# A change to a kernel

A Trainium2 kernel in Tile. Each change is traced through the code before it is run; then its result is given, and at the end why.

## The inputs

From the reference program:

~~~python
D_MODEL = 1024
BATCH = 1
SEQ = 512
DEPTH = 2
GRID_W = 64
CTX_LEN = 256
N_MOD = 6
EPS = 1e-6
D_CONV = 512
CONV_K = 31
ATT_HEADS = 8
ATT_KV_HEADS = 2
ATT_HD = 64
ATT_GROUPS = ATT_HEADS // ATT_KV_HEADS
ROPE_THETA = 10000.0
Q_BLOCK = 128
RET_HEADS = 8
RET_DK = 64
RET_DV = 64
RET_CHUNK = 128
D_FF = 2816
FFN_K = 3
N_BRANCH = 3
IN_SIZES = (2 * D_CONV, ATT_HEADS * ATT_HD, ATT_KV_HEADS * ATT_HD, ATT_KV_HEADS * ATT_HD,
            RET_HEADS * RET_DK, RET_HEADS * RET_DK, RET_HEADS * RET_DV, RET_HEADS * RET_DV,
            N_BRANCH * D_MODEL)
IN_COLS = sum(IN_SIZES)
IN_SPLITS = tuple(sum(IN_SIZES[:i + 1]) for i in range(len(IN_SIZES) - 1))
kernel_name = "hybrid_conv_gqa_retention_dit_block"
~~~

The reference program's inputs, by name, type and shape:

~~~text
x: float32 [1, 512, 1024]
c: float32 [1, 1024]
ctx: float32 [1, 256, 1024]
c_ctx: float32 [1024]
w_ada: float32 [2, 1024, 6144]
b_ada: float32 [2, 6144]
norm1_g: float32 [2, 1024]
w_in: float32 [2, 1024, 6912]
b_in: float32 [2, 6912]
conv_dw_w: float32 [2, 31, 512]
conv_dw_b: float32 [2, 512]
conv_ln_g: float32 [2, 512]
conv_ln_b: float32 [2, 512]
q_norm_g: float32 [2, 64]
k_norm_g: float32 [2, 64]
ret_decay_logit: float32 [2, 2, 8]
ret_gn_g: float32 [2, 512]
w_pa: float32 [2, 512, 1024]
w_pb: float32 [2, 512, 1024]
w_pc: float32 [2, 512, 1024]
w_out: float32 [2, 1024, 1024]
norm2_g: float32 [2, 1024]
w_up: float32 [2, 1024, 5632]
ffn_dw_w: float32 [2, 3, 2816]
ffn_dw_b: float32 [2, 2816]
w_down: float32 [2, 2816, 1024]
final_norm_g: float32 [1024]
~~~

## The kernel

This version passes the check below. Parts that the changes do not touch are left out, as marked.

~~~python
from contextlib import ExitStack, contextmanager
import numpy as np
import concourse.bass as bass
import concourse.tile as tile
from concourse import mybir
F32 = mybir.dt.float32
F32R = mybir.dt.float32r
AF = mybir.ActivationFunctionType
ALU = mybir.AluOpType
AX = mybir.AxisListType
PSUM = bass.MemoryType.PSUM
P = 128
D = 1024
KC = D // P
SEQ = 512
CTX = 256
TALL = SEQ + CTX
DEPTH = 2
EPS = 1e-6
CONV_K = 31
DFF = 2816
NFF = DFF // P
SUB = 1024
NUP = 74
NSUB = 140
START = ((0, 256, 2), (256, 256, 0), (512, 256, 4), (768, 256, 0))
ND = 4
RAWB, RAWS = 2, 6
WB = 4
NSLOT = 45
# ... lines 31 to 37 stand in the diff
FIRST = (1, 2)
RSPLIT = (2, 3)
EARLY = 6
FILL = 5
PEP, DVP, LATE = (4,), (2, 3), (5,)
NADA = 24 + 8 * len(PEP)
ROWS = 1552
V_BIN, V_N1, V_N2, V_CW, V_CB, V_LG, V_LB, V_GN, V_FW, V_FB, V_ADA, V_N = (
    0, 54, 62, 70, 194, 198, 202, 206, 210, 276, 298, 346)
R_Q, R_KV, R_RV, R_QG, R_QGP, R_KG, R_KGP, R_DEC = 0, 512, 768, 1280, 1344, 1408, 1472, 1536
C_ID, C_FOLD, C_BLK, C_MF, C_MB = 0, 128, 256, 384, 512
ALL = [(0, SEQ), (SEQ, CTX)]
LAT = [(0, SEQ)]
HALF = TALL // 2
EVEN = [(0, HALF), (HALF, HALF)]
Q = 4 * P
def even(segs):
    return EVEN if len(segs) > 1 else segs
def kinds(pts):
    for pt, o, c in pts:
        a = max(0, min(c, SEQ - o))
        if a:
            yield pt[:, :a], o, a
        if a < c:
            yield pt[:, a:c], o + a, c - a
def spans(segs):
# ... lines 64 to 70 stand in the diff
    first = range(UPFIRST)
    out = [(n, c) for c in first for n in ("11", "12")] + [(n, c) for n in ("S2", "S1", "S3") for c in first]
    for c in range(UPFIRST - 1):
        out += [("22", c), ("S4", c)]
    for c in range(UPFIRST, NFF):
        out += [("11", c), ("22", c - 1), ("S4", c - 1)]
        if c in CUTAT:
            out.append((CUTAT[c],))
        out += [("12", c), ("S2", c), ("S1", c), ("S3", c)]
    return out + [("22", NFF - 1), ("S4", NFF - 1)]
def up_blocks(c, row, half):
    return [(("w_up", 0, (4 * half + j) * P, row * DFF + c * P), P) for j in range(4)]
def parts(segs):
    if len(segs) > 1:
        return [[s] for s in segs]
    n = segs[0][1] // 2
    return [[(0, n)], [(n, n)]]
class Stream:
    def __init__(self, k, dram):
        self.k, self.dram = k, dram
        self.items, self.units, self.need, self.blocks = [], [0], [], []
        self.ab, self.de = {}, {}
        def load():
            self.blocks.append([])
            return len(self.blocks) - 1
        def tiles(n):
            for _ in range(n):
                self.items.append(load())
                self.units.append(self.units[-1] + 2)
                self.need.append(len(self.blocks))
        tiles(NUP)
        for x in up_order():
# ... lines 103 to 107 left out
            if name == "11":
                self.ab[c] = load()
                self.blocks[-1] = up_blocks(c, 0, 0) + up_blocks(c, 0, 1)
            elif name == "S2":
                self.de[c] = load()
# ... lines 113 to 117 left out
        self.limit = self.total = len(self.items)
        self.raw, self.s1 = {}, {}
# ... lines 120 to 123 left out
        self.off = SUB
        self.kept = None
        self.tag = 0
    def issue(self, upto):
        while self.issued < min(upto, self.need[self.limit - 1]):
            i = self.issued
            t = self.k.raw_pool.tile([P, SUB], F32, tag="raw", name=f"raw{i}")
            self.k.nc.sync.dma_start(t, self.dram[i])
            self.raw[i] = t
            self.issued += 1
    def operand(self, name, c):
        nc = self.k.nc
        a, b = (self.raw[self.ab[c]][:, o:o + Q] for o in (0, Q))
        add = lambda out, x, y: nc.vector.tensor_tensor(out, x, y, op=ALU.add)
# ... lines 138 to 141 left out
        if name == "S4":
            add(b, a, b)
            return b
        d, e = (self.raw[self.de[c]][:, o:o + Q] for o in (0, Q))
        if name == "22":
            return d
        if name == "S2":
# ... lines 149 to 153 left out
        return self.s1.pop(c) if name == "S1" else e
    def prepare(self, base):
        nc, pool = self.k.nc, self.k.wpool
        base = max(base, 0)
        while self.done < self.limit and self.units[self.done + 1] - self.units[base] <= 2 * WB:
# ... lines 159 to 161 left out
            if isinstance(x, tuple):
                r = self.operand(*x)
                t = pool.tile([P, SUB], F32R, tag=("whi", "wlo")[self.tag], name=f"wop{i}")
                self.tag = 1 - self.tag
                hi, lo = t[:, :Q], t[:, Q:]
            else:
                r = self.raw.pop(x)
                hi = pool.tile([P, SUB], F32R, tag="whi", name=f"whi{i}")
                lo = pool.tile([P, SUB], F32R, tag="wlo", name=f"wlo{i}")
            nc.scalar.activation(hi, r, AF.Copy)
# ... lines 172 to 175 left out
    def keep(self, cols):
        self.kept = self.cur + (self.off + cols > SUB)
# ... lines 178 to 180 left out
    def step(self, held=0):
        self.split.pop(self.cur, None)
# ... lines 183 to 185 left out
    def next(self, key, cols, held=0):
        if self.off + cols > SUB:
            self.step(held)
        hi, lo = self.split[self.cur]
        o = self.off
        self.off += cols
        self.blocks[self.items[self.cur]].append((key, cols))
        return hi[:, o:o + cols], lo[:, o:o + cols]
    def next_operand(self, *x):
        self.step()
        self.off = SUB
        assert self.items[self.cur] == x
        return self.split[self.cur]
class Side:
    def __init__(self, gen, rate):
        self.gen, self.rate = gen, rate
        self.credit = 0.0
        self.alive = True
    def step(self):
        try:
            return next(self.gen)
# ... lines 207 to 209 left out
    def feed(self, us):
        self.credit += us * self.rate
        while self.alive and self.credit > 0:
# ... lines 213 to 217 left out
    def finish(self):
        while self.alive:
            self.step()
class Kern:
    def __init__(self, ctx, tc, io):
        self.tc, self.nc, self.io = tc, tc.nc, io
# ... lines 224 to 226 left out
        self.cpool = ep(tc.tile_pool(name="consts", bufs=1))
        self.raw_pool = ep(tc.tile_pool(name="raw", bufs=RAWS))
# ... lines 229 to 234 left out
    def nm(self, s):
        self.n += 1
        return f"{s}_{self.n}"
# ... lines 238 to 245 left out
    def mm(self, out, w, x, start, stop):
# ... lines 247 to 269 left out
        self.sides = [s for s in self.sides if s.alive]
    def side(self, gen, rate=1.0):
        s = Side(gen, rate)
        self.sides.append(s)
        return s
    def finish(self, *ss):
        for s in ss:
            s.finish()
        self.sides = [s for s in self.sides if s.alive]
    def blocks(self, key, n):
        return [self.W.next(key(k), P) for k in range(n)]
    def chunk(self, pts, w, x, k, n):
        (wh, wl), (xh, xl) = w, x
        for i, (w, x) in enumerate(((wh, xh), (wh, xl), (wl, xh))):
            for pt, o, c in pts:
                self.mm(pt, w, x[:, o:o + c], k == 0 and i == 0, k == n - 1 and i == 2)
    def dense(self, key, xs, segs, ws=None, bank=None):
        pts = [((bank or self.dps)()[:, :c], o, c) for o, c in segs]
        n = len(xs)
        for k in range(n):
# ... lines 290 to 296 stand in the diff
                evac(m, pts)
            self.tick(self.cost)
        for m in range(lead, KC - hold):
# ... lines 300 to 305 stand in the diff
            for k in range(n):
                ws[-1].append(self.W.next(key(m, k), P))
                if k == 0:
                    tiles.append(self.W.cur)
        tiles.append(self.W.cur + (self.W.off == SUB))
        gen = None
        halves = parts(segs)
        for i, hs in enumerate(halves):
            for j, m in enumerate(range(KC - hold, KC)):
                evac(m, self.dense(None, xs, hs, ws[j]))
                if i == len(halves) - 1:
                    ws[j] = None
                    self.W.release(tiles[j + 1])
                if gen:
                    for _ in range(1 + KC // hold):
                        next(gen, None)
                self.tick(self.cost)
            if gen:
                for _ in gen:
                    pass
            gen = norm(hs)
        self.W.release()
        return gen
    def pair(self, banks, ws, xs, segs, mid=None):
        n = len(xs)
        for k in range(n):
            if k == FILL and mid:
                next(mid, None)
            for pts, w in zip(banks, ws):
                part = [(pt[:, a - o:a - o + b], a, b) for pt, o, c in pts for a, b in segs if o <= a < o + c]
                self.chunk(part, w[k], xs[k], k, n)
        self.cost = len(ws) * n * 3 * sum(c for _, c in segs) * 0.000425
    def group(self, keys, xs, segs):
        self.W.keep(P)
        ws = [self.blocks(key, len(xs)) for key in keys]
        banks = [[(self.dps()[:, :c], o, c) for o, c in segs] for _ in keys]
        self.pair(banks, ws, xs, segs)
        self.W.release()
        return banks
    def win(self, m, segs):
        l = self.l
        return self.dense(lambda k: ("w_in", l, k * P, m * P), self.h, even(segs))
    def split(self, t, width, name):
        nc = self.nc
        hi, lo = self.S(name + "h", F32R), self.S(name + "l", F32R)
        nc.scalar.activation(hi[:, :width], t[:, :width], AF.Copy)
        nc.vector.tensor_tensor(lo[:, :width], t[:, :width], hi[:, :width].bitcast(F32), op=ALU.subtract)
        return hi, lo
    def setup(self):
        nc, io, cp = self.nc, self.io, self.cpool
# ... lines 356 to 360 left out
        nc.gpsimd.dma_start(cv, io["cvec"])
        nc.gpsimd.dma_start(self.cst, io["cst"])
        self.fg = cp.tile([P, KC], F32, name="fg")
        self.vecs, self.hbin, self.hln, self.mod, self.coef = [], [], [], [], []
        for l in range(DEPTH):
            v = cp.tile([P, V_N], F32, name=f"vec{l}")
            if l == 0:
                nc.gpsimd.dma_start(v, io["vecs"][l])
# ... lines 369 to 383 left out
    def setup2(self):
        nc, cp = self.nc, self.cpool
        nc.sync.dma_start(self.fg, self.io["fg"])
        nc.sync.dma_start(self.vecs[1], self.io["vecs"][1])
# ... lines 388 to 398 left out
    def ada_load(self, l, pc, c0, w, slots=False):
        size, end = (TALL if slots else SUB), KC * w
        for a in range(0, end, size):
            i = len(self.ada_blocks)
            b = min(a + size, end)
            if slots:
                raw = self.S("adar")
            else:
                raw = self.raw_pool.tile([P, SUB], F32, tag="raw", name=f"rawa{i}")
            self.nc.sync.dma_start(raw[:, :b - a], self.io["wada"][i][:, :b - a])
            self.ada_blocks.append((l, pc * D + c0, w, a, b))
            yield raw, a, b
    def ada_part(self, l, pc, c0, w, raws=None):
        nc = self.nc
        v, mod = self.vecs[l], self.mod[l]
        pt = self.ps()
        for raw, a, b in raws or self.ada_load(l, pc, c0, w):
            o = a
            while o < b:
                kc, c = divmod(o, w)
                q, m = kc % 4, min(w - c, b - o)
                self.mm(pt[32 * q:32 * q + 32, c:c + m], self.cc[:, kc, :], raw[:, o - a:o - a + m], kc < 4, kc >= 4)
# ... lines 421 to 424 left out
        b0 = 8 * pc + c0 // P
# ... lines 426 to 431 left out
        self.mm(pf, self.fold, g, True, True)
# ... lines 433 to 438 left out
        self.coefs(l, pc, c0 // P, n, 2)
        yield 0.7
    def coefs(self, l, pc, a, n, nv):
        nc = self.nc
        v, cf = self.vecs[l], self.coef[l]
        m = self.mod[l][:, 8 * pc + a:8 * pc + a + n, :nv]
        if pc in (1, 4):
            o, vo = (0, V_N1) if pc == 1 else (KC, V_N2)
            gv = v[:, vo + a:vo + a + n].rearrange("p (c o) -> p c o", o=1)
            d = cf[:, o + a:o + a + n, :nv]
            nc.vector.tensor_scalar(d, m, 1.0, -0.5, op0=ALU.add, op1=ALU.mult)
            nc.vector.tensor_tensor(d, d, gv.to_broadcast([P, n, nv]), op=ALU.mult)
        elif pc == 2:
            nc.vector.tensor_scalar(cf[:, 2 * KC + a:2 * KC + a + n, :nv], m, 0.5, None, op0=ALU.mult)
    def ada(self, l, pieces):
        for pc in pieces:
            for c0 in (0, 512):
                yield from self.ada_part(l, pc, c0, 512)
    def ada_rows(self, l, pieces):
        nc = self.nc
        v = self.vecs[l]
        if self.crow is None:
            self.crow = [self.S("crow") for _ in range(3)]
            for t, o, w in zip(self.crow, (0, TALL, 2 * TALL), (TALL, TALL, 512)):
                nc.gpsimd.dma_start(t[:, :w], self.io["crow"][:, o:o + w])
                th = self.S("crowt")
                nc.scalar.activation(th[:, :w], t[:, :w], AF.Tanh, scale=0.5)
                nc.vector.tensor_scalar(th[:, :w], th[:, :w], 0.5, 0.5, op0=ALU.mult, op1=ALU.add)
                nc.vector.tensor_tensor(t[:, :w], t[:, :w], th[:, :w], op=ALU.mult)
# ... lines 468 to 479 stand in the diff
                        nc.vector.scalar_tensor_tensor(out, raw[:, a:b], 1.0, t[:, o:o + b - a], op0=ALU.mult,
                                                       op1=ALU.mult, accum_out=acc[:, c, j, h:h + 1])
                    yield 1.3
            m = self.mod[l][:, 8 * pc:8 * pc + 8, :nv]
            bias = v[:, V_ADA + 8 * pc:V_ADA + 8 * pc + 8].rearrange("p (c o) -> p c o", o=1)
            nc.vector.tensor_tensor(m, acc[:, :, :nv, 0], acc[:, :, :nv, 1], op=ALU.add)
            nc.vector.tensor_tensor(m, m, bias.to_broadcast([P, KC, nv]), op=ALU.add)
            self.coefs(l, pc, 0, KC, nv)
            yield 0.5
    def ada_late(self, l, parts):
        for x in parts:
            yield from self.ada_rows(l, x)
            l += 1
        self.crow = None
    def rstd2(self, pts, name, y=None):
        nc = self.nc
        y, t = y or self.S(name), self.S(name + "t")
        for pt, o, c in pts:
            nc.scalar.activation(y[:, o:o + c], pt, AF.Abs_reciprocal_sqrt, bias=self.eps[:, 0:1])
        for pt, o, c in pts:
# ... lines 500 to 504 left out
    def sq_add(self, m, x, segs, last=False):
# ... lines 506 to 517 left out
    def sq_rstd(self, segs, y):
        pts = []
        for o, c in segs:
            pt = self.ps()
            sqs = [self.sq] if self.sq2 is None else [self.sq, self.sq2]
            for i, t in enumerate(sqs):
                self.mm(pt[:, :c], self.ones, t[:, o:o + c], i == 0, i == len(sqs) - 1)
# ... lines 525 to 527 left out
    def norm(self, l, which, xs, out):
        r = self.S("rstd")
        def gen(segs):
# ... lines 531 to 540 left out
        return gen
    def split_tokens(self, l, xs, ops):
        nc = self.nc
        r = self.S("rstd")
        raw = {}
        def block(name, i, half, k0, segs):
            cf, sh = self.coef[l], self.mod[l]
            t = raw[name, i] = self.S("b")
            for e in range(2):
                k = k0 + 2 * i + e
                for o, c in spans(segs):
                    j, d = o // SEQ, slice(e * HALF + o - half, e * HALF + o - half + c)
                    nc.vector.scalar_tensor_tensor(t[:, d], xs[k][:, o:o + c], cf[:, KC + k, j:j + 1], r[:, o:o + c],
                                                   op0=ALU.mult, op1=ALU.mult)
                    nc.scalar.activation(t[:, d], t[:, d], AF.Identity, bias=sh[:, 24 + k, j:j + 1])
        def parts(name, t, i):
            ops.setdefault(name, [None, None])[i] = self.split(t, TALL, "h")
        def gen(segs):
            half = segs[0][0]
            self.sq_rstd(segs, r)
            yield
            if not half:
                for name, k0 in (("11", 0), ("12", 4)):
                    for i in range(2):
                        block(name, i, half, k0, segs)
                        yield
                        parts(name, raw[name, i], i)
                        yield
                return
            t3, t2 = [None, None], [None, None]
# ... lines 571 to 600 stand in the diff
        cf = self.coef[l][:, which * KC + k, :]
        t = self.S("ht")
        for o, c in segs:
            s, j = slice(o, o + c), o // SEQ
            self.nc.vector.scalar_tensor_tensor(t[:, s], x[:, s], cf[:, j:j + 1], r[:, s], op0=ALU.mult, op1=ALU.mult)
        return t
    def modulated2(self, l, t, which, k, segs, out):
        nc = self.nc
        sh = self.mod[l][:, (0 if which == 0 else 24) + k, :]
        hi, lo = out
        for o, c in segs:
            s, j = slice(o, o + c), o // SEQ
            nc.scalar.activation(hi[:, s], t[:, s], AF.Identity, bias=sh[:, j:j + 1])
        for o, c in segs:
            s, j = slice(o, o + c), o // SEQ
            self.last_lo = nc.vector.scalar_tensor_tensor(lo[:, s], t[:, s], sh[:, j:j + 1], hi[:, s].bitcast(F32),
                                                          op0=ALU.add, op1=ALU.subtract)
    def gate_from(self, pts, m):
        t = self.S("sg")
        for pt, o, c in pts:
# ... lines 621 to 625 left out
        for pt, o, c in pts:
# ... lines 627 to 631 left out
    def conv_gen(self, us, segs):
# ... lines 633 to 636 left out
        for c in range(4):
            while us[c] is None:
# ... lines 639 to 657 left out
            elif c == 1:
# ... lines 659 to 662 left out
        for o, n in segs:
            pt = self.ps()
            self.mm(pt[:, :n], self.ones5, tot[:, o:o + n], True, True)
# ... lines 666 to 680 left out
        for o, n in segs:
            pt = self.ps()
            self.mm(pt[:, :n], self.ones5, sq[:, o:o + n], True, True)
# ... lines 684 to 697 left out
    def row_vectors(self, l):
        nc, io = self.nc, self.io
        self.rows = self.cpool.tile([P, ROWS - R_QG], F32, tag="rows", name=self.nm("rows"))
        q = nc.gpsimd if l else nc.sync
        q.dma_start(self.rows, io["rows"][l][:, R_QG:])
        full, self.rows = self.rows, _Off(self.rows, R_QG)
        self.brow1, self.brow2 = self.S("brow1"), self.S("brow2")
        q.dma_start(self.brow1, io["rows"][l][:, 0:768])
        q.dma_start(self.brow2[:, :512], io["rows"][l][:, 768:1280])
# ... lines 707 to 771 left out
    def ret_gen(self, p, rk, rq, sg, ctxq):
# ... lines 773 to 796 left out
        scs = [self.S("rsc") for _ in range(2)]
        lasts = []
        for a, n in ((0, 4), (4, 2))[:1 + ctxq]:
            pts = [self.ps() for _ in range(2)]
            with self.pe_order():
                for t in range(n):
                    for hh, pt in enumerate(pts):
                        r = slice(64 * hh, 64 * hh + 64)
                        self.mm(pt[:, tile(t)], rk[r, tile(a + t)], rq[r, tile(a + t)], t == 0, t == n - 1)
            for hh, (sc, pt) in enumerate(zip(scs, pts)):
# ... lines 807 to 815 left out
        with self.pe_order(last_k):
            for part in order:
                st = self.ps()
                sts.append(st)
                for j, (k, i, t) in enumerate(part):
                    self.mm(st[:, tile(j)], k[:, tile(i)], self.rv[t][:, 2 * p * 64:2 * p * 64 + P], j == 0,
# ... lines 822 to 828 left out
        for j in range(1, 5):
            for d, x in enumerate((F, B)):
# ... lines 831 to 839 left out
        pc = self.ps() if ctxq else None
        with self.pe_order(*lasts):
            for t in range(nq):
                out, j = (po, t) if t < 4 else (pc, t - 4)
                for hh, sc in enumerate(scs):
                    self.mm(out[64 * hh:64 * hh + 64, tile(j)], self.rv[t][:, heads(hh)], sc[:, tile(t)], j == 0, False)
            for t in range(4):
                self.mm(po[:, tile(t)], F[:, tile(1 + t)], qf[:, tile(t)], False, False)
                self.mm(po[:, tile(t)], B[:, tile(4 - t)], qb[:, tile(t)], False, t == 3)
            if ctxq:
                self.mm(pc[:, tile(1)], F[:, tile(0)], qf[:, tile(5)], False, False)
                self.mm(pc[:, tile(0)], B[:, tile(0)], qb[:, tile(4)], False, True)
        yield 2.9 + 0.8 * ctxq
        segs = ALL if ctxq else LAT
# ... lines 854 to 860 left out
        outs = [(po, 0, SEQ)] + ([(pc[:, :CTX], SEQ, CTX)] if ctxq else [])
        for pt, o, c in outs:
# ... lines 863 to 865 left out
        for o, c in segs:
            pt = self.ps()
            self.mm(pt[:, :c], self.blk, o2[:, o:o + c], True, True)
# ... lines 869 to 875 left out
        for pt, o, c in outs:
# ... lines 877 to 880 left out
    def rv_unit(self, u):
        nc = self.nc
        for tt, pt in self.tm(self.wcols(2816 + 256 * u), 6):
# ... lines 884 to 887 left out
            nc.vector.tensor_reduce(m, d3, axis=AX.X, op=ALU.add)
# ... lines 889 to 891 left out
    def tm(self, wb, nt):
        for tt in range(nt):
            pt = self.dps()
            ts = slice(tt * P, tt * P + P)
            for k in range(KC):
                xh, xl = self.h[k]
                wh, wl = wb[k]
                for i, (x, w) in enumerate(((xh, wh), (xl, wh), (xh, wl))):
                    self.mm(pt[:, :256], x[:, ts], w, k == 0 and i == 0, k == KC - 1 and i == 2)
            yield tt, pt[:, :256]
            self.tick(2.65)
    def tm_chunks(self, wb, tiles, mid=None):
        n = len(tiles)
        banks = [self.dps() for _ in range((n + 1) // 2)]
        out = [(t, banks[j // 2][:, 256 * (j % 2):256 * (j % 2) + 256]) for j, t in enumerate(tiles)]
        for k in range(KC):
            if k == FILL and mid:
                next(mid, None)
            wh, wl = wb[k]
            for j, (t, pt) in enumerate(out):
                xh, xl = (a[:, t * P:t * P + P] for a in self.h[k])
                for i, (x, w) in enumerate(((xh, wh), (xl, wh), (xh, wl))):
                    self.mm(pt, x, w, k == 0 and i == 0 and j % 2 == 0,
                            k == KC - 1 and i == 2 and (j % 2 == 1 or j == n - 1))
        return out
    def start(self):
        nc = self.nc
        ada, xs = {}, []
        total = self.W.limit
        for k in range(KC):
            xs.append(self.S("x"))
            nc.sync.dma_start(xs[k], self.io["xt"][k])
        for c0, w, n in START:
            for pc in (1, 0):
                ada[pc, c0] = list(self.ada_load(0, pc, c0, w, True))
            self.W.limit = n
            self.W.issue(n)
# ... lines 929 to 931 left out
        self.W.limit = total
        return out
    def first_products(self, xs, ada):
        nc = self.nc
        n = TALL // P
        pieces = {c0: [self.ada_part(0, pc, c0, w, ada[pc, c0]) for pc in (1, 0)] for c0, w, _ in START}
        def go(stage, c0):
            for part in pieces[c0]:
                for _ in range(len(ada[1, c0]) + 1 if stage == 0 else 1):
                    next(part)
        def products(k, units=(0, 1)):
            for u in units:
                wh, wl = wb[u][k % 4]
                for t in range(n):
                    pt = banks[u][t // 2][:, 256 * (t % 2):256 * (t % 2) + 256]
                    xh, xl = (a[:, t * P:t * P + P] for a in self.h[k])
                    for i, (x, y) in enumerate(((xh, wh), (xl, wh), (xh, wl))):
                        self.mm(pt, x, y, k == 0 and i == 0 and t % 2 == 0, k == KC - 1 and i == 2 and t % 2 == 1)
        def weights(c):
            self.W.limit = 2 * c + 2
            return [[self.W.next(("w_in", 0, k * P, col), 256) for k in range(4 * c, 4 * c + 4)] for col in (1536, 1024)]
# ... lines 953 to 1002 left out
    def wcols(self, c0):
        return [self.W.next(("w_in", self.l, k * P, c0), 256, k // 4) for k in range(KC)]
    def rope_tables(self, q):
        nc = self.nc
        base = self.S("rope")
        q.dma_start(base[:, :512], self.io["rope"])
# ... lines 1009 to 1021 left out
    def qk_post(self, raw, nh, t0, nt, tab, dst, scale=None, rs=None):
# ... lines 1023 to 1026 left out
        nc.scalar.activation(sq[:, :w], raw[:, :w], AF.Square)
        ss, y0, t = self.sm(16, "qss"), self.sm(16, "qy0") if rs is None else rs, self.sm(16, "qt")
        n = nt * nh
        nc.vector.tensor_reduce(ss[:, :n], sq[:, :w].rearrange("p (a d) -> p a d", d=64), axis=AX.X, op=ALU.add)
# ... lines 1031 to 1037 left out
        for i in range(nt):
            tt = t0 + i
            q = raw[:, i * nh * 64:(i + 1) * nh * 64]
# ... lines 1041 to 1061 left out
            nc.scalar.activation(d4[:, :, 1, :], d4[:, :, 0, :], AF.Copy)
            pend.append((tt, dd))
            if len(pend) > QLAG:
                self.qk_transposes(nh, dst, *pend.pop(0))
# ... lines 1066 to 1070 left out
        pt = self.ps()
# ... lines 1072 to 1074 left out
    def kv_unit(self, prods=None):
        nc = self.nc
        kraw, self.vt = self.S("kraw"), self.S("vt")
        for tt, pt in prods or self.tm(self.wcols(1536), 6):
# ... lines 1079 to 1081 left out
        self.kk = [(self.S("kh", F32R), self.S("kl", F32R)) for _ in range(2)]
        def dst(tt, pt):
            ts = slice(tt * P, tt * P + P)
            for h, (hi, lo) in enumerate(self.kk):
                ph = pt[:, h * P:h * P + P]
                nc.scalar.activation(hi[:, ts], ph, AF.Copy)
                nc.vector.tensor_tensor(lo[:, ts], ph, hi[:, ts].bitcast(F32), op=ALU.subtract)
        return self.qk_post(kraw, 2, 0, 6, self.tabs[1], dst, 0.125)
    def q_unit(self, u, nt, prods=None):
        nc = self.nc
        raws = [self.S("qraw") for _ in range((nt + 2) // 3)]
        for tt, pt in prods or self.tm(self.wcols(1024 + 256 * u), nt):
            o = (tt % 3) * 256
            nc.vector.tensor_tensor(raws[tt // 3][:, o:o + 256], pt, self.brow1[:, 256 * u:256 * u + 256], op=ALU.add)
        qq = self.qq[u] = [self.S("qq", F32R) for _ in range((4 * nt + 5) // 6)]
        def dst(tt, pt):
            i = 0
            while i < 4:
# ... lines 1100 to 1102 left out
                nc.scalar.activation(q, ph, AF.Copy)
                nc.vector.tensor_tensor(q[64:P, :], ph[64:P, :], q[64:P, :].bitcast(F32), op=ALU.subtract)
                i += n
        def gen():
            for i, raw in enumerate(raws):
                n = min(3, nt - 3 * i)
                o = (u * 6 + 3 * i) * 4
                yield from self.qk_post(raw, 4, 3 * i, n, self.tabs[0], dst, rs=self.qrs[:, o:o + 4 * n])
        return gen()
    def att_gen(self, nt, ready):
        nc = self.nc
        out = {}
        def scores(h, tt):
# ... lines 1116 to 1121 left out
            pts = [self.ps() for _ in segs]
            for i, k in enumerate((kh, kl)):
                for pt, (o, c) in zip(pts, segs):
                    self.mm(pt[:, :c], q, k[:, o:o + c], i == 0, i == 1)
            mx, sm = self.sm(4, "amx"), self.sm(4, "asm")
            for j, (pt, (o, c)) in enumerate(zip(pts, segs)):
                nc.vector.tensor_reduce(mx[:, j:j + 1], pt[:, :c], axis=AX.X, op=ALU.max, negate=True)
# ... lines 1129 to 1133 left out
            for j, (pt, (o, c)) in enumerate(zip(pts, segs)):
# ... lines 1135 to 1141 left out
            w = sum(c for _, c in segs)
            nc.vector.tensor_scalar(pr[:, :w], pr[:, :w], sm[:, 3:4], None, op0=ALU.mult)
            return pr, w
        def trans(pr, w):
            t = self.S("probt")
            for o in range(0, w, 512):
# ... lines 1148 to 1151 left out
                nc.scalar.activation(t[:, o:o + c], pt[:, :c], AF.Copy)
            return t
        def pv(hp, tt, ts, w):
# ... lines 1155 to 1158 left out
            for i in range(n):
                vv = self.vt[:, (kt0 + i) * P + g:(kt0 + i) * P + g + 64]
                for hh in range(2):
                    self.mm(po[64 * hh:64 * hh + 64, :P], vv, ts[hh][:, i * P:i * P + P], i == 0, i == n - 1)
            if tt == 0:
                out[hp] = self.S("att")
            nc.scalar.activation(out[hp][:, tt * P:tt * P + P], po[:, :P], AF.Copy)
            if tt == nt - 1:
                self.spill(self.att_sp[hp], out.pop(hp), nt * P)
        steps = [(hp, tt) for hp in range(4) for tt in range(nt)]
        q1, q2 = [], []
        n = len(steps)
        for i in range(n + 2):
            cur, tr = [], []
            old = q1.pop(0) if 1 <= i <= n else None
            for hh in range(2):
                if i < n:
                    hp, tt = steps[i]
                    if tt == 0 and hh == 0:
                        ready(hp)
# ... lines 1179 to 1187 left out
            if i >= 2:
                pv(*steps[i - 2], *q2.pop(0))
# ... lines 1190 to 1201 left out
        for pt, o, c in pts:
# ... lines 1203 to 1218 left out
    def branch(self, bi, name, ys, segs, merged, ths=(), after_split=None, before_last=None):
# ... lines 1220 to 1222 left out
        ys.clear()
# ... lines 1224 to 1226 left out
        lead = LEADB[l][bi]
        for m in range(KC):
            th = ths.pop(0) if ths else self.gate(bi, m, segs)
            if m == KC - 1 and before_last:
                before_last()
            if m < lead:
                held.append(th)
                if m < lead - 1:
                    continue
                pps = self.group([lambda k, m=m: (name, l, k * P, m * P) for m in range(lead)], yy, even(segs))
            else:
                held, pps = [th], [self.dense(lambda k: (name, l, k * P, m * P), yy, even(segs))]
            for i, (th, pp) in enumerate(zip(held, pps), m + 1 - len(pps)):
# ... lines 1240 to 1268 left out
    def run(self):
        nc, io = self.nc, self.io
# ... lines 1271 to 1273 left out
        self.W = Stream(self, io["wstream"])
# ... lines 1275 to 1278 left out
        xs = []
        for l in range(DEPTH):
# ... lines 1281 to 1283 left out
            T = SEQ if last else TALL
# ... lines 1285 to 1289 left out
            gen = self.layer_mixers(l, last, segs, T, xs, xsp, first, h2)
            xs, first = self.ffn(l, h2, xs, segs, T, gen, xsp, xup)
    def out_norm(self, xs):
        nc = self.nc
        r = self.S("rstd")
        def gen(segs):
# ... lines 1296 to 1299 left out
            for k in range(KC):
                nc.vector.tensor_tensor(xs[k][:, s], xs[k][:, s], r[:, s], op=ALU.mult)
                nc.sync.dma_start(self.io["out"][k][:, s], xs[k][:, s])
                yield
        return gen
    def layer_mixers(self, l, last, segs, T, xs, xsp, first, h2):
        nc, io = self.nc, self.io
        ada = self.side(self.ada(l, PEP), ADAR[0]) if l == 0 else None
# ... lines 1308 to 1310 left out
        self.rvt = [self.S("rv") for _ in range(4)]
# ... lines 1312 to 1316 left out
        def scaled(gen, rate):
            for us in gen:
                yield None if us is None else us / rate
        def mixers():
            def ready(hp):
# ... lines 1322 to 1326 left out
            yield from scaled(self.att_gen(nt, ready), ATTR[l])
# ... lines 1328 to 1330 left out
            nc.gpsimd.dma_start(self.ij[:, :4 * P + 2], io["ij"])
            self.ret_tables()
            for p in range(4):
                while self.ret_in[p] is None:
                    yield None
                a, self.ret_in[p] = self.ret_in[p], True
                yield from scaled(self.ret_gen(p, *a, not last), RETR[l])
# ... lines 1338 to 1341 left out
        for step in ORDER[l].split():
            kind, i = step[0], int(step[1:] or 0)
            if kind == "K":
                qk[step] = self.side(self.kv_unit(first.pop(0) if first else None))
            elif kind == "Q":
                qk[step] = self.side(self.q_unit(i, nt, first.pop(0) if first else None))
            elif kind == "R":
                self.rv_unit(i)
            elif kind == "A":
                mix = self.side(mixers())
            elif kind == "G":
                us[i] = self.glu(i, segs, T)
            elif kind == "C":
                conv = self.side(self.conv_gen(us, segs), CONVR[l])
            elif kind == "P":
                while self.att_done < min(4, i + ATT_LEAD[l]) or self.ret_done < i - RET_LEAD[l]:
                    mix.step()
                self.ret_in[i] = self.ret_inputs(i, segs, T)
            elif kind == "T":
                ths.append(self.gate(2, len(ths), segs))
        self.finish(mix)
        if l == 0:
            self.finish(ada)
            ada = self.side(self.ada_late(l, [DVP + LATE]), ADAR[1])
        else:
            ada = self.side(self.ada_late(l, [(2, 3, 4)]), ADAR[2])
# ... lines 1368 to 1370 left out
        self.finish(conv)
        mm = []
        def load():
            if last:
                self.load_x(xs, lambda k: xsp[k], SEQ)
            else:
                self.load_x(xs, lambda k: io["xt"][k], TALL)
        def early():
            self.h = None
            mm.extend(self.split(m, T, "mg") for m in merged[:EARLY])
        self.branch(0, "w_pa", self.conv_out, segs, merged, (), load, early)
        if ada:
            self.finish(ada)
        mm.extend(self.split(m, T, "mg") for m in merged[EARLY:])
        merged.clear()
        g1 = self.coef[l][:, 2 * KC:3 * KC, :]
        def evac(m, pts):
            for pt, o, c in kinds(pts):
                s, j = slice(o, o + c), o // SEQ
                nc.vector.scalar_tensor_tensor(xs[m][:, s], pt, g1[:, m, j:j + 1], xs[m][:, s],
# ... lines 1391 to 1397 stand in the diff
        ada = Side(self.ada_late(l, [(), (1, 0)]) if l == 0 else self.ada_late(l, [LATE]), ADAR[3])
        cuts = [(0, 6), (6, 12), (12, 17), (17, 22)] if l else CUTS
        after = {8: [0], 14: [1], 22: [2]}
        hid = {}
        g2 = self.mod[l][:, 40:48, :]
        def up_g(c, pg):
            y = self.S("fy")
            w = lambda k: v[:, V_FW + 3 * c + k:V_FW + 3 * c + k + 1]
            for pt, o, n in pg:
                nc.scalar.activation(y[:, o:o + n], pt, AF.Identity, scale=w(1), bias=v[:, V_FB + c:V_FB + c + 1])
            for pt, o, n in pg:
                nc.vector.scalar_tensor_tensor(y[:, o + 1:o + n], pt[:, :n - 1], w(0), y[:, o + 1:o + n],
                                               op0=ALU.mult, op1=ALU.add)
                nc.vector.scalar_tensor_tensor(y[:, o:o + n - 1], pt[:, 1:n], w(2), y[:, o:o + n - 1],
                                               op0=ALU.mult, op1=ALU.add)
            nc.scalar.activation(y[:, :T], y[:, :T], AF.Silu)
            self.tick(self.cost)
            return y
        def up_v(c, y, pv):
            for pt, o, n in pv:
# ... lines 1418 to 1421 left out
        def up_first(n):
            self.W.keep(P)
            ws = [self.blocks(key, KC) for c in range(n) for key in keys(c)]
            banks = [[(self.dps()[:, :c], o, c) for o, c in segs] for _ in ws]
            a, b = parts(segs)
            self.pair(banks, ws, h2, a, gen)
            for _ in gen:
                pass
            if n == 1:
                self.pair(banks, ws, h2, b)
            else:
                tile = self.W.kept
                for i, w in enumerate(ws):
                    self.pair(banks[i:i + 1], [w], h2, b)
                    ws[i] = w = None
                    self.W.release(tile + i + 1)
            self.W.release()
            for c in range(n):
                up_v(c, up_g(c, banks[2 * c]), banks[2 * c + 1])
        def up(c):
            kg, kv = keys(c)
            y = up_g(c, self.dense(kg, h2, segs))
# ... lines 1444 to 1452 stand in the diff
                        nc.tensor.matmul(pt, w[:, b], x, start=start and k == 0 and i == 0, stop=k == 3 and i == 2,
                                         skip_group_check=not start)
            one, two = slice(0, HALF), slice(HALF, TALL)
            def p11(c):
                X[c], g[c], val[c] = self.dps()[:, :HALF], self.S("fg"), self.S("fv")
                product(X[c], "11", c)
                nc.scalar.activation(g[c][:, one], X[c], AF.Copy)
            def p12(c):
# ... lines 1461 to 1466 stand in the diff
            def s1(c):
                Z[c] = (self.ps() if 0 < c < UPFIRST else self.dps())[:, :HALF]
                product(Z[c], "S1", c)
            def s3(c):
                product(X[c], "S3", c, False)
                nc.scalar.activation(val[c][:, two], X[c], AF.Copy, scale=-1.0)
                nc.vector.tensor_tensor(val[c][:, two], val[c][:, two], Z[c], op=ALU.subtract)
            def p22(c):
                product(X[c], "22", c, False)
                nc.scalar.activation(val[c][:, one], X.pop(c), AF.Copy, scale=-1.0)
            def s4(c):
                product(Z[c], "S4", c, False)
                gc = g.pop(c)
                nc.vector.tensor_tensor(gc[:, two], gc[:, two], Z.pop(c), op=ALU.add)
                y = self.S("fy")
                w = lambda k: v[:, V_FW + 3 * c + k:V_FW + 3 * c + k + 1]
                nc.scalar.activation(y, gc, AF.Identity, scale=w(1), bias=v[:, V_FB + c:V_FB + c + 1])
                for o, n in ALL:
                    nc.vector.scalar_tensor_tensor(y[:, o + 1:o + n], gc[:, o:o + n - 1], w(0), y[:, o + 1:o + n],
                                                   op0=ALU.mult, op1=ALU.add)
                    nc.vector.scalar_tensor_tensor(y[:, o:o + n - 1], gc[:, o + 1:o + n], w(2), y[:, o:o + n - 1],
                                                   op0=ALU.mult, op1=ALU.add)
                nc.scalar.activation(y, y, AF.Silu)
                vc = val.pop(c)
# ... lines 1491 to 1510 stand in the diff
                pts = self.dense(lambda k: key(p)(m, k), [hid[c] for c in range(*cuts[p])], EVEN, None, self.ps)
                for pt, o, c in kinds(pts):
                    nc.scalar.activation(t[:, o:o + c], pt, AF.Copy, scale=g2[:, m, o // SEQ:o // SEQ + 1])
                nc.gpsimd.dma_start(xup[m], t, accum_op=ALU.add)
                ada.feed(self.cost)
            for i in range(*cuts[p]):
                del hid[i]
        def evac(m, pts):
            for pt, o, c in pts:
                s, j = slice(o, o + c), o // SEQ
                nc.vector.scalar_tensor_tensor(xs[m][:, s], pt, g2[:, m, j:j + 1], xs[m][:, s],
                                               op0=ALU.mult, op1=ALU.add)
        def evac_last(m, pts):
            evac(m, pts)
            self.sq_add(m, xs[m], [(o, c) for _, o, c in pts], m == KC - 1)
            if l + 1 == DEPTH:
                for _, o, c in pts:
                    s = slice(o, o + c)
                    nc.scalar.activation(xs[m][:, s], xs[m][:, s], AF.Copy, scale=self.fg[:, m:m + 1])
        def key(p):
            return lambda m, k: ("w_down", l, (cuts[p][0] + k) * P, m * P)
        if l == 0:
            for k in range(KC):
                nc.sync.dma_start(xup[k], xs[k])
            up_seven()
            ada.finish()
            h2.clear()
            for k in range(KC):
                xs.append(self.S("x"))
                nc.gpsimd.dma_start(xs[k], xup[k])
            self.row_vectors(l + 1)
        else:
            up_first(FIRST[l])
        for c in range(FIRST[l], NFF if l else 0):
            up(c)
            ada.feed(self.cost)
            if c == 8:
                ada.finish()
            for p in after.get(c + 1, []):
                for m in range(KC):
                    evac(m, self.dense(lambda k: key(p)(m, k), [hid[c] for c in range(*cuts[p])], segs))
                    self.tick(self.cost)
                for i in range(*cuts[p]):
                    del hid[i]
        h2.clear()
        self.h = []
        norm = self.out_norm(xs) if l + 1 == DEPTH else self.norm(l + 1, 0, xs, self.h)
        gen = self.last_chunks(key(-1), [hid[c] for c in range(*cuts[-1])], segs, HOLDD[l], evac_last, norm, 0 if l else LEADD)
        hid.clear()
        if l + 1 == DEPTH:
            for _ in gen:
                pass
            return None, None
        self.l = l + 1
        self.W.keep(256)
        wb = self.wcols(1536)
        prods = self.tm_chunks(wb, range(4), gen)
        for _ in gen:
            pass
        prods += self.tm_chunks(wb, range(4, 6))
        del wb
        self.W.release()
# ... lines 1573 to 1575 left out
class _Off:
    def __init__(self, t, off):
        self.t, self.off = t, off
    def __getitem__(self, key):
        p, c = key
        return self.t[p, c.start - self.off:c.stop - self.off]
class _Rv:
    def __init__(self, slots, t):
        self.slots, self.t = slots, t
    def __getitem__(self, key):
        p, c = key
# ... lines 1587 to 1590 left out
def _blocks(tiles, arrs):
    out = np.empty((len(tiles), P, SUB), np.float32)
    for t, blocks in zip(out, tiles):
# ... lines 1594 to 1597 left out
        assert off == SUB
# ... lines 1599 to 1620 left out
def kernel(**inputs):
# ... lines 1622 to 1635 left out
    arrays["wadt"] = np.ascontiguousarray(a["w_ada"].transpose(0, 2, 1)).reshape(DEPTH, 48, P, D)
# ... lines 1637 to 1653 left out
    io = {}
    shapes = {k: v.shape for k, v in arrays.items()}
    shapes["wstream"] = (DEPTH * NSUB, P, SUB)
    shapes["wada"] = (NADA, P, SUB)
    for k, s in shapes.items():
        io[k] = nc.dram_tensor(k, s, F32, kind="ExternalInput").ap()
    io["out"] = nc.dram_tensor("out_t", (KC, P, SEQ), F32, kind="ExternalOutput").ap()
    with _tile.TileContext(nc) as tc, ExitStack() as ctx:
        k = Kern(ctx, tc, io)
        k.run()
    arrays["wstream"] = _blocks(k.W.blocks, a)
    wada = np.zeros((NADA, P, SUB), np.float32)
    for i, (l, c, w, o, e) in enumerate(k.ada_blocks):
# ... lines 1667 to 1672 left out
~~~

## The check

Each version is built for the chip and then run in the instruction-level simulator with its race detector on. The run must end, and the outputs must be finite and agree with the reference within bounds. A version can fail by a data race, a semaphore race, a deadlock, NaN or inf, wrong values, a read of memory that it has not written, or a refusal by the build. The simulator fills memory that was never written with NaN and refuses most reads of bytes that still belong to an earlier tile. Tile gives a tile its slot at its first write; tiles of one tag take their slots in the order in which the code first writes them, while other ready work may be reordered; a deadlock over slots is found when the kernel is built. The race detector takes semaphore waits and drains, with what follows from them, as order. Queue order serves between TensorE's matmuls and transposes, except in the row-tile case below; on another engine it does not order a compute instruction's write after an earlier compute instruction's read, whatever the distance. It also counts as data races, when nothing orders them, two engines on one PSUM bank and 32-partition quadrant, reads included; two matmuls from different row tiles of one tiling mode into one bank and quadrant; and two Pool instructions in which different Q7 cores both read or both write the same 16 partitions, the cores being counted from each operand's start partition. A wait on an engine's compute instruction covers its earlier compute instructions. Most reads of SBUF or PSUM bytes last written under another tensor's name are refused, padding included.

## Change 1, to the kernel above

~~~diff
--- before.py
+++ after.py
@@ -31,7 +31,7 @@
 ORDER = ('K Q0 R0 Q1 A R1 G0 C G1 G2 G3 P0 P1 P2 P3 T T T T',
          'K Q0 Q1 R0 A G0 C R1 G1 G2 G3 P0 P1 P2 P3 T T T T T T')
 ATT_LEAD, RET_LEAD = (3, 2), (1, 1)
-ATTR, RETR, CONVR, ADAR = (1.0, 1.0), (1.4, 1.6), (0.4, 0.4), (0.06, 0.28, 0.4, 0.55)
+ATTR, RETR, CONVR, ADAR = (1.0, 1.0), (1.4, 1.6), (0.4, 0.4), (0.06, 0.28, 0.4, 0.33)
 QLAG = 2
 HOLDO, HOLDD = (4, 4), (4, 6)
 LEADO, LEADD, LEADB = 2, 2, ((0, 0, 0), (4, 0, 4))
@@ -64,7 +64,7 @@
     for o, c in segs:
         a = max(0, min(c, SEQ - o))
         yield from [(o, a)] * (a > 0) + [(o + a, c - a)] * (a < c)
-UPFIRST = 2
+UPFIRST = 3
 CUTS = ((0, 4), (4, 8), (8, 12), (12, 16), (16, NFF))
 CUTAT = {5: 0, 9: 1, 13: 2, 17: 3}
 def up_order():
@@ -290,7 +290,7 @@
             self.chunk(pts, ws[k] if ws else self.W.next(key(k), P), xs[k], k, n)
         self.cost = n * 3 * sum(c for _, c in segs) * 0.000425
         return pts
-    def last_chunks(self, key, xs, segs, hold, evac, norm, lead=0):
+    def last_chunks(self, key, xs, segs, hold, evac, norm, lead=0, limit=None):
         n = len(xs)
         if lead:
             for m, pts in enumerate(self.group([lambda k, m=m: key(m, k) for m in range(lead)], xs, segs)):
@@ -300,6 +300,8 @@
             evac(m, self.dense(lambda k: key(m, k), xs, segs))
             self.tick(self.cost)
         self.W.keep(P)
+        if limit:
+            self.W.limit = limit
         ws, tiles = [], []
         for m in range(KC - hold, KC):
             ws.append([])
@@ -468,12 +470,19 @@
                 yield 1.8
         rows, rest = self.crow, D - TALL
         row = [((rows[0], 0, 0, TALL), (rows[2], 0, TALL, D)), ((rows[1], 0, 0, TALL), (rows[2], rest, TALL, D))]
-        for pc in pieces:
+        loaded = []
+        def load(i):
+            if i < KC * len(pieces):
+                pc, c = pieces[i // KC], i % KC
+                loaded.append(self.raw_pool.tile([P, SUB], F32, tag="raw", name=f"rowa{l}_{pc}_{c}"))
+                nc.gpsimd.dma_start(loaded[-1], self.io["wadt"][l, 8 * pc + c])
+        load(0)
+        for n, pc in enumerate(pieces):
             nv = 2 if pc < 2 or l + 1 < DEPTH else 1
             acc = self.sm(32, "adag").rearrange("p (c j h) -> p c j h", j=2, h=2)
             for c in range(KC):
-                raw = self.raw_pool.tile([P, SUB], F32, tag="raw", name=f"rowa{l}_{pc}_{c}")
-                nc.gpsimd.dma_start(raw, self.io["wadt"][l, 8 * pc + c])
+                raw = loaded.pop(0)
+                load(KC * n + c + 1)
                 for j in range(nv):
                     for h, (t, o, a, b) in enumerate(row[j]):
                         out = raw[:, a:b] if j == nv - 1 else self.S("junk")[:, :b - a]
@@ -571,30 +580,28 @@
             for i in range(2):
                 for name, k0 in (("u", 0), ("v", 4)):
                     block(name, i, half, k0, segs)
-                    yield
                 u, v, b = raw["u", i], raw["v", i], raw["11", i]
                 t3[i], t2[i] = self.S("t3"), self.S("t2")
                 nc.vector.tensor_tensor(t3[i], v, u, op=ALU.subtract)
                 nc.vector.scalar_tensor_tensor(t2[i], t3[i], -1.0, b, op0=ALU.mult, op1=ALU.subtract)
-                yield
                 parts("S2", t2[i], i)
-                yield
+            yield "S2"
             for i in range(2):
                 u, b = raw["u", i], raw["11", i]
                 nc.vector.tensor_tensor(u, b, u, op=ALU.subtract)
                 parts("S1", u, i)
-                yield
+            yield "S1"
             for i in range(2):
                 parts("S3", t3[i], i)
-                yield
+            yield "S3"
             for i in range(2):
                 b = raw["12", i]
                 nc.vector.scalar_tensor_tensor(t2[i], t2[i], -1.0, b, op0=ALU.mult, op1=ALU.subtract)
                 parts("22", t2[i], i)
-                yield
+            yield "22"
             for i in range(2):
                 parts("S4", raw["v", i], i)
-                yield
+            yield "S4"
             raw.clear()
         return gen
     def modulated1(self, l, x, r, which, k, segs):
@@ -1391,7 +1398,8 @@
                                                op0=ALU.mult, op1=ALU.add)
             self.sq_add(m, xs[m], [(o, c) for _, o, c in pts], m == KC - 1)
         norm = self.norm(l, 1, xs, h2) if last else self.split_tokens(l, xs, h2)
-        return self.last_chunks(lambda m, k: ("w_out", l, k * P, m * P), mm, even(segs), HOLDO[l], evac, norm, LEADO)
+        return self.last_chunks(lambda m, k: ("w_out", l, k * P, m * P), mm, even(segs), HOLDO[l], evac, norm, LEADO,
+                                None if l else NUP + 2 * UPFIRST)
     def ffn(self, l, h2, xs, segs, T, gen, xsp, xup):
         nc = self.nc
         v = self.vecs[l]
@@ -1444,9 +1452,9 @@
             up_v(c, y, self.dense(kv, h2, segs))
         def up_seven():
             X, Z, g, val = {}, {}, {}, {}
-            def product(pt, name, c, start=True):
-                wh, wl = self.W.next_operand(name, c)
-                for k in range(4):
+            def product(pt, name, c, start=True, ws=None, ks=range(4)):
+                wh, wl = ws or self.W.next_operand(name, c)
+                for k in ks:
                     xh, xl = (a[:, k % 2 * HALF:(k % 2 + 1) * HALF] for a in h2[name][k // 2])
                     b = slice(k * P, k * P + P)
                     for i, (w, x) in enumerate(((wh, xh), (wh, xl), (wl, xh))):
@@ -1461,6 +1469,13 @@
                 pt = self.ps()[:, :HALF]
                 product(pt, "12", c)
                 nc.vector.tensor_tensor(g[c][:, one], g[c][:, one], pt, op=ALU.add)
+            def s2_first():
+                ws = [self.W.next_operand("S2", c) for c in range(UPFIRST)]
+                for ks in ((0, 1), (2, 3)):
+                    for c in range(UPFIRST):
+                        product(X[c], "S2", c, False, ws[c], ks)
+                for c in range(UPFIRST):
+                    nc.scalar.activation(g[c][:, two], X[c], AF.Copy)
             def s2(c):
                 product(X[c], "S2", c, False)
                 nc.scalar.activation(g[c][:, two], X[c], AF.Copy)
@@ -1491,20 +1506,21 @@
                 nc.vector.tensor_tensor(vc, vc, y, op=ALU.mult)
                 hid[c] = self.split(vc, T, "hid")
             steps = {"11": p11, "12": p12, "S2": s2, "S1": s1, "S3": s3, "22": p22, "S4": s4}
-            n, started = 0, False
-            for x in up_order():
+            ready = {"11", "12"}
+            for n, x in enumerate(up_order()):
                 if len(x) == 1:
                     down(x[0])
                     continue
-                if x[0] == "S2" and not started:
-                    started = True
-                    for _ in gen:
-                        pass
-                    xs.clear()
-                steps[x[0]](x[1])
-                n += 1
-                if n == 1:
+                while x[0] not in ready:
+                    ready.add(next(gen))
+                if x == ("S2", 0):
+                    self.W.limit = self.W.total
+                    s2_first()
+                elif x[0] != "S2" or x[1] >= UPFIRST:
+                    steps[x[0]](x[1])
+                if n == 0:
                     next(gen)
+            xs.clear()
         def down(p):
             for m in range(KC):
                 t = self.S("dx")
~~~

### Trace

1. The hunks in order.
- `ADAR[3]` goes from 0.55 to 0.33: pacing of the `ada` side in `ffn`.
- `UPFIRST` goes from 2 to 3: item order of the weight stream, live `dps`/`ps` tiles, live `S` slots.
- `last_chunks` gains `limit` and sets `self.W.limit`.
- `ada_rows` loads one `rowa` tile ahead, tag "raw", `RAWS` = 6 slots.
- `split_tokens` yields once per operand, with its name.
- The `w_out` call passes `NUP + 2 * UPFIRST` = 80 for layer 0.
- `product` gains `ws`, `ks`.
- New `s2_first`: three weight operands held, tags "whi"/"wlo", banks `X[0..2]`.
- The driver of `up_seven` pulls `gen` by name, and `xs.clear()` moves to the end.

2. Stream count. `up_order` with `UPFIRST` = 3 gives 6 items ("11","12"), 9 items (S2, S1, S3), 4 items ("22","S4" for c = 0, 1), 7 for each c = 3..21, and 2 at the end: 6+9+4+133+2 = 154 = 7×22. With 2 it was 4+6+2+140+2 = 154. The 44 `ab`/`de` loads are unchanged, so `NSUB` = 140 stands. `CUTAT` keys are all at least 3. Items 74..79 are the six "11"/"12" operands, so limit 80 ends just before ("S2",0). `issue` is capped at `need[79]`, and `self.W.limit = self.W.total` runs before the first `next_operand("S2", c)`.

3. Generator handshake. For the second half, `gen` yields None after `sq_rstd`, then "S2", "S1", "S3", "22", "S4". At n = 0, `next(gen)` consumes the None. At n = 6, ("S2",0), one `next` returns "S2"; n = 9 gets "S1", n = 12 "S3", n = 15 "22", n = 16 "S4". That is six pulls for six yields, so no StopIteration occurs. `raw.clear()` after the last yield never runs. Each `h2[name]` is split before its first product. The in-place `u = b - u` follows the writes of `t3[i]` in trace order, so `t3` holds v − u as before.

4. Accumulation in `s2_first`. `start=start and k == 0 and i == 0` is false throughout, as in `s2`. `X[c]` holds product "11" with its bits set, and `p11` copied it to `g[c][:, one]` earlier. Order is k = 0,1 for c = 0,1,2, then k = 2,3. The three `X[c]` are separate live tiles, so separate banks. The Trainium skill, PSUM page, states that a matmul without `first_mm` adds where the bit is set and that `last_mm` changes nothing, so the interleave leaves each sum intact. The copies to `g[c][:, two]` follow the last k of all three. Items ("S2",1) and ("S2",2) are then skipped by the `elif`, and the stream cursor already stands on item 82, so ("S1",0) meets its assert.

5. Weight tiles held in `s2_first`. Does the lookahead wait on a slot that a held tile keeps? `prepare` admits items while `units[done+1] - units[base] <= 2 * WB` = 8. A tuple item takes one tile, tags alternating. The unit per tuple item is in lines left out; one tile per item suggests 1. With base at item 82 and no `keep`, tiles for 80..89 would be traced: ten tiles, five per tag, against `WB` = 4. Items 88 and 89 need the slots of 80 and 81, released after the `s2_first` matmuls. Those matmuls need only tiles 80..82 and `h2["S2"]`. The waiting writes are ScalarE copies; the S2 splits precede them and the `X[c]` copies follow. Tile places a first write only once a slot is free, and other ready work may pass, so this alone forms no cycle.

6. Raw slots at ("S2",0). "11" loads `ab[c]` and "S2" loads `de[c]`. `ab[c]` is last touched at S4 (`add(b, a, b)`), `de[c]` at "22" or later (`return d`). Preparing items 80..82 needs ab0..2 and de0..2 live together: six tiles, equal to `RAWS` = 6, against four before. ab0 frees only after item 90, ("S4",0). The next load, ab3, belongs to item 93. If `issue` traces it early, it waits for de0 or ab0 to free at items 89 and 90, which need no seventh slot. Items 89 and 90 need weight slots of 81 and 82, freed by `s2_first`. The chain resolves with zero margin. No `rowa` tile is live here: the previous `ada` was finished before `w_out`, and the new one is first fed in `down(0)`. The limit keeps de0..2 from being traced before ("S2",0). The storage of `self.s1` is in lines left out.

7. PSUM. `X[0..2]` come from `dps`, `Z[0]` from `dps`, `Z[1]`, `Z[2]` from `ps` by `0 < c < UPFIRST`. That is four `dps` tiles, equal to `ND` = 4, and two `ps` tiles. `p11(3)` allocates `X[3]` after ("22",0), ("S4",0), ("22",1), ("S4",1), which pop X0, Z0, X1, Z1. If `dps` rotates over fixed banks, X3 lands after X0, whose last read in `p22(0)` precedes it. X4 and later see at most X, X and Z live. The bodies of `ps` and `dps` are left out.

8. `S` slots against `NSLOT` = 45. At the "S2" pull, live: `xs` 8, `r` 1, raws 11/12/u/v 8, splits of 11 and 12 8, `g` 3 (`val` is first written in `s3`), t3/t2 4, S2 splits 4: 36. `mm` can add to this only while a `w_out` product that reads it is still to run. The old code drained `gen` at once with `xs` still listed: 8+1+8+8+2+4+20 = 51, above 45. A constant of the passing code contradicts that count, so slots are not held by the Python list but released after the last access, or `xs` is emptied in omitted lines. Under last-access release, `xs` frees after its `xup` stores and the `block` reads, and the late `xs.clear()` holds nothing. Near the first S4 the count is 28 splits plus 6 plus few raws, below 45. `xs.clear()` still precedes `xs.append` in `ffn`.

9. `ada_rows` prefetch. `load(0)` writes tile 0; trip c pops tile c and loads index 8n+c+1; the guard `i < KC * len(pieces)` stops the last one, and covers empty `pieces`. Index 8 maps to `pieces[1]`, c = 0, correctly. Each tile is DMA-written before its reads. One prefetched tile now stays live across `yield 1.3`, beside the current tile where a second `j` is still to read it, between `down` calls, while the stream holds ab and de for c−1 and c plus lookahead: up to 4 + 2 + lookahead against 6. Its readers are VectorE instructions that need `crow`, the tile, `acc` and, for j = 0, a `junk` slot; once these are there, Tile may place them ahead. The lower rate 0.33 leaves the rest to `ada.finish()`, which precedes the reads of `mod[1]` in `norm`.

10. Weighing. No wrong value, unwritten read or race follows from the printed lines. The only open fault is a possible slot deadlock at build: raw at 6 of 6, `dps` at 4 of 4, and the held `rowa` tile; each traced chain resolved. The riskiest new access is `ws[0]` read after two further `next_operand` steps; its tile stays live until `product(X[c], "S2", c, False, ws[c], ks)`, and `NUP + 2 * UPFIRST` bounds the earlier lookahead. The forecast is a pass.

Verdict before the run: it passes the check (chance of passing: 66 in 100).

### Result

The version read memory that it had not written, or went out of bounds.

~~~text
RuntimeError: Attempt to read data for sbuf tensor mod1_88 (id: 13) accessed memory that's uninitialized
~~~

## Trying a fix

The message says that `mod1_88`, likely the layer 1 `mod` tile, was read where nothing had written it. In `ffn` for l = 1 the side writes only piece 5, columns 40:48, which `g2` reads. `after = {8: [0], ...}` starts the first down products when c = 7, but `ada.finish()` stands at `c == 8`. Up to then only pacing serves: six feeds, c = 2..7, of 8*3*512*0.000425 = 5.22. At 0.55 they give 17.2; at 0.33, 10.3. The side needs likely 3*1.8 for `crow` plus 8*1.3 = 15.8 before it writes `mod`. The `ADAR` line set this off. The repair must finish the side before the first `evac`; tying it to `min(after)` keeps the new rate and depends on no pacing.

~~~diff
--- before.py
+++ after.py
@@ -1561,5 +1561,5 @@
             up(c)
             ada.feed(self.cost)
-            if c == 8:
+            if c + 1 == min(after):
                 ada.finish()
             for p in after.get(c + 1, []):
~~~

At c = 7 the side now writes piece 5 before the first `evac` reads `g2`, whatever the rate. Outside the side generators, the other printed readers of what they write into `mod` already follow a finish. The new risk is a burst of about five row tiles beside the weight stream in the six raw slots, which could stall the build; each row tile frees after its own VectorE reads, so no cycle is expected. A race or wrong values behind this stop remain possible. A pass is likely. Chance of passing: 88 in 100.

The patched version passed the check.

The patched version passes, so the fault was the write of layer 1's piece 5, which was traced after its first read; it was not run on a chip. The patch cures it whatever rate the side is given, and keeps every hunk of the change. It gives up the spreading of the remaining rows past c = 7. A separate rate for layer 1 could also serve, but would depend on pacing again. The 3*1.8 follows from the printed loop over `self.crow` and the `yield 1.8` in the diff; the way `feed` spends credit rests on left-out lines. If `feed` subtracts each yield, the burst at c = 7 is smaller than the try says: four row tiles are still to be read, and three of them are still to be loaded.

## Why change 1 failed

The rule comes from the code: a `Side` emits instructions only when fed, stepped or finished, and dependencies follow trace order. So a read traced before the side's write is not made to wait for it. Before the change, credit alone protected these lines: 17.2 against 15.8, if `feed` subtracts each yield (lines left out; not run). A chip would be harmed too, since the first `w_down` part would be scaled by stale SBUF bytes.

The trace in hindsight. Step 9 went wrong: "The lower rate 0.33 leaves the rest to `ada.finish()`, which precedes the reads of `mod[1]` in `norm`." That holds for layer 0 only. It assumed that every reader of the side's output follows a `finish`. The line that builds `ada` uses `ADAR[3]` for both layers, and no step visited the layer 1 loop, whose printed lines put the first read one trip before the finish. The credit at 0.33 falls short even of the 10.4 for the eight chunks alone.

Step 10 was therefore false in "No wrong value, unwritten read or race follows". The slot deadlock left open in steps 5 to 7 and 10 did not occur: the patched version keeps those lines and builds.

To carry over. When a change lowers the rate of a side generator, list for every layer that uses the rate the first reader of what it writes, and check that a `finish` precedes that reader. Where none does, add up the credit fed against the yields before the write.
